# A change to a kernel

A Trainium2 kernel in raw Bass. Each change is traced through the code before it is run; then its result is given, and at the end why.

## The inputs

From the reference program:

~~~python
D_MODEL = 2048
BATCH = 1
SEQ = 512
DEPTH = 1
DEC_BATCH = 8
DEC_SEQ = 1
PAST_LEN = 256
PAGE_SIZE = 128
HEAD_DIM = 64
N_HEADS = 16
D_ATTN = N_HEADS * HEAD_DIM
D_CONV = D_MODEL - D_ATTN
CONV_W = 3
DIL_STEPS = 128
DILATIONS = (1, 4, 16)
WINDOWS = tuple(DIL_STEPS * d for d in DILATIONS)
W_MAX = max(WINDOWS)
N_BUCKETS = 32
MAX_EXACT = N_BUCKETS // 2
MAX_DIST = W_MAX
D_FF = ((8 * D_MODEL + 2) // 3 + 255) // 256 * 256
D_PLE = 256
EPS = 1e-6
SPLITS = [D_ATTN, 2 * D_ATTN, 3 * D_ATTN, 3 * D_ATTN + D_CONV, 3 * D_ATTN + 2 * D_CONV]
D_IN = 3 * D_ATTN + 3 * D_CONV
kernel_name = "hymba_dilated_swa_shortconv_step"
_drawn_inputs = setup_inputs
def setup_inputs(seed: int = 0) -> dict:
    key = jax.random.key(seed)
    ks = jax.random.split(key, 24)
    f32 = jnp.float32
    nrm = lambda k, shape, s=1.0: jax.random.normal(k, shape, f32) * s
    gain = lambda k, shape: 1.0 + 0.05 * jax.random.normal(k, shape, f32)
    L_buf = min(W_MAX, PAST_LEN)
    return {
        "x_prompt": nrm(ks[0], (BATCH, SEQ, D_MODEL)),
        "x_sample": nrm(ks[1], (DEC_BATCH, DEC_SEQ, D_MODEL)),
        "p_prompt": nrm(ks[2], (DEPTH, BATCH, SEQ, D_PLE)),
        "p_sample": nrm(ks[3], (DEPTH, DEC_BATCH, DEC_SEQ, D_PLE)),
        "cache_k": nrm(ks[4], (DEPTH, DEC_BATCH, L_buf, N_HEADS, HEAD_DIM)),
        "cache_v": nrm(ks[5], (DEPTH, DEC_BATCH, L_buf, N_HEADS, HEAD_DIM)),
        "state_conv": nrm(ks[6], (DEPTH, DEC_BATCH, CONV_W - 1, D_CONV)),
        "rel_bias": nrm(ks[7], (N_BUCKETS, N_HEADS), 0.5),
        "g_mix": gain(ks[8], (DEPTH, D_MODEL)),
        "w_in": nrm(ks[9], (DEPTH, D_MODEL, D_IN), D_MODEL ** -0.5),
        "q_norm": gain(ks[10], (DEPTH, HEAD_DIM)),
        "k_norm": gain(ks[11], (DEPTH, HEAD_DIM)),
        "conv_w": nrm(ks[12], (DEPTH, CONV_W, D_CONV), CONV_W ** -0.5),
        "g_attn_out": gain(ks[13], (DEPTH, D_ATTN)),
        "g_conv_out": gain(ks[14], (DEPTH, D_CONV)),
        "w_out": nrm(ks[15], (DEPTH, D_ATTN + D_CONV, D_MODEL), (D_ATTN + D_CONV) ** -0.5),
        "g_ffn": gain(ks[16], (DEPTH, D_MODEL)),
        "w_gate": nrm(ks[17], (DEPTH, D_MODEL, D_FF), D_MODEL ** -0.5),
        "w_up": nrm(ks[18], (DEPTH, D_MODEL, D_FF), D_MODEL ** -0.5),
        "w_down": nrm(ks[19], (DEPTH, D_FF, D_MODEL), D_FF ** -0.5),
        "g_ple": gain(ks[20], (DEPTH, D_MODEL)),
        "w_ple_gate": nrm(ks[21], (DEPTH, D_MODEL, D_MODEL), D_MODEL ** -0.5),
        "w_ple_proj": nrm(ks[22], (DEPTH, D_PLE, D_MODEL), D_PLE ** -0.5),
    }
def setup_inputs(seed=0):
    import zlib
    import numpy as np
    out = dict(_drawn_inputs(seed))
    spreads = {}
    factors = {'g_ple': 21.502}
    for name, (base, spread) in spreads.items():
        noise = np.random.default_rng([zlib.crc32(name.encode()), seed]).standard_normal(out[name].shape)
        drawn = base * np.exp(spread * noise) if base else spread * noise
        out[name] = __import__('jax').numpy.asarray(drawn.astype(out[name].dtype))
    for name, factor in factors.items():
        out[name] = (out[name] * factor).astype(out[name].dtype)
    return out
~~~

## The kernel

This version passes the check below. Parts that the changes do not touch are left out, as marked.

~~~python
from contextlib import ExitStack
import numpy as np
import concourse.bass as bass
from concourse import mybir
F32 = mybir.dt.float32
F32R = mybir.dt.float32r
ALU = mybir.AluOpType
ACT = mybir.ActivationFunctionType
X = mybir.AxisListType.X
P = 128
D_MODEL, SEQ, DEC, PAST = 2048, 512, 8, 256
HEADS, HD = 16, 64
# ... lines 13 to 17 left out
EPS = 1e-6
MASKED = -1e30
T = SEQ + DEC
HALF = T // 2
KT = D_MODEL // P
KA = D_ATTN // P
KC = D_CONV // P
QB = SEQ // P
# ... lines 26 to 35 left out
KCACHE = PAST // P
# ... lines 37 to 45 left out
G_UNITS = 7 * PAIRS
U_D = U_G + G_UNITS
# ... lines 48 to 56 left out
T_GATE = T_PLE + KT
ROWS = dict(mix=0, ffn=KT, ple=2 * KT, attn=3 * KT, conv=3 * KT + KA, taps=3 * KT + KA + KC)
# ... lines 59 to 74 stand in the diff
def bucket_table():
    dist = SEQ - 1 - np.arange(BIAS_W)
# ... lines 77 to 89 left out
class Span:
    def __init__(self, first, per=0, turn=0):
        assert first % HILO == 0 and per % HILO == 0
        self.first, self.per, self.turn = first, per, turn
    def count(self, u):
        return self.turn * self.per + (self.first + u + 1)
    def landed(self, u):
        first = self.first - G_UNITS if self.first >= U_D else self.first
        return self.turn * (16 * self.per // RAW) + 16 * ((first + u) // RAW + 1)
def build(nc, x_prompt, x_sample, p_prompt, p_sample, cache_k, cache_v, state_conv, rel_bias, g_mix,
# ... lines 100 to 111 left out
    def sem(name):
        return ctx.enter_context(nc.semaphore(name))
# ... lines 114 to 118 left out
    cols = sb("cols", [P, N_ROWS])
    ident = sb("ident", [P, P])
    ones = sb("ones", [P, P])
    rstd = sb("rstd", [P, T])
    gsq = sb("gsq", [P, T])
    tmp = sb("tmp", [P, 4, T])
# ... lines 125 to 129 left out
    res, act_t, acc_h = tmp[:, 0:2, :], tmp[:, 2, :], tmp[:, 3, :]
    lower = ExitStack()
    slots_a = sb("slots_a", [P, KT // 2, 2, T], F32R, lower)
    hid = sb("hid", [P, KT, T], scope=lower)
# ... lines 134 to 137 left out
    acc_conv, acc_attn = sums[:, 0, :], sums[:, 1, :]
    rstd_attn = acc_conv
    mix = ExitStack()
# ... lines 141 to 157 left out
    kv = sb("kv", [P, DEC * KCACHE, P], scope=mix)
# ... lines 159 to 165 left out
    p_cols = sb("p_cols", [P, 3, 2 * DEC], scope=mix)
# ... lines 167 to 169 left out
    x_nat = sb("x_nat", [P, QB, D_MODEL], scope=start)
    xs_nat = sb("xs_nat", [DEC, D_MODEL], scope=start)
# ... lines 172 to 191 left out
    last = ExitStack()
# ... lines 193 to 208 left out
    after = ExitStack()
# ... lines 210 to 219 left out
    def mixed(t):
        return (slots_c if t < KT // 2 else slots_a)[:, t % (KT // 2), :, :]
# ... lines 222 to 234 left out
    aux = ctx.enter_context(nc.psum_tensor("aux", [P, 4, 512], F32))
    BANK_S, BANK_D, BANK_T, BANK_O = range(4)
    def halves(tile):
        return tile.rearrange("p (h t) -> p h t", h=2)
    def bank(at):
# ... lines 240 to 248 stand in the diff
    s_unit = sem("unit_multiplied")
    s_read = sem("product_read")
    s_x = sem("operand_tile_split")
    s_xhi = sem("operand_hi_written")
    l_rows, l_xs, l_table, l_state = sem("rows_landed"), sem("xs_landed"), sem("table_landed"), sem("state_landed")
    l_x = [sem(f"x_landed{g}") for g in range(PIECES)]
    l_mix = sem("mix_gain_landed")
    s_const, s_tr0, s_cp0, s_xt = sem("constants"), sem("start_transposed"), sem("start_copied"), sem("xt_copied")
    s_xsq, s_vk = sem("x_squared"), sem("first_vk_scaled")
# ... lines 258 to 260 left out
    s_sq, s_ssq, s_root, s_inv = sem("squared"), sem("heads_summed"), sem("root_ready"), sem("inverse_ready")
# ... lines 262 to 265 left out
    s_ident, s_sqs, s_zero, s_pad = (sem("identity_cleared"), sem("squares_step"), sem("squares_cleared"),
# ... lines 267 to 273 left out
    l_kc, l_vc, l_row = sem("cached_k_landed"), sem("cached_v_landed"), sem("row_bias_landed")
    s_qb, s_mul, s_key, s_str, s_row, s_sexp, s_pc, s_spv, s_out = (
# ... lines 276 to 284 stand in the diff
    l_f = [sem(f"hidden_landed{c}") for c in range(CHUNKS)]
# ... lines 286 to 295 left out
    FIRST = Span(0)
    block = ctx.enter_context(nc.Block())
    @block.sync
    def _(sp):
        def load(at, u, w, k0, nk, col, width=P):
            if not (at.first + u < RAW):
                sp.wait_ge(s_wlo, at.count(u) - RAW)
                sp.sem_inc(s_freed, 1)
# ... lines 304 to 316 stand in the diff
            with sp.Fori(0, 2) as i:
# ... lines 318 to 328 left out
        def block_pair(i, first=False, last=False):
# ... lines 330 to 349 left out
        block_pair(0, first=True)
# ... lines 351 to 394 left out
    def _(pe):
        mm = nc.tensor.matmul
        def unit(at, u, operand, tiles, slot, first, last, ready=None, between=None):
            pe.wait_ge(s_wlo, at.count(u))
            for n, kt in enumerate(tiles):
# ... lines 400 to 409 left out
                for h in range(2):
                    mm(acc[:, slot, h, 0:HALF], w_h, x[:, 1, h * HALF:(h + 1) * HALF], start=False, stop=False)
                for h in range(2):
                    done = mm(acc[:, slot, h, 0:HALF], w_l, x[:, 0, h * HALF:(h + 1) * HALF], start=False, stop=end)
# ... lines 414 to 420 stand in the diff
            mm(out, hi, rlo, start=False, stop=False)
            return mm(out, lo, rhi, start=False, stop=end)
        def attention(a, g):
            if g in (3, 5, 7, 9):
                pair_of = (g - 3) // 2
                q0 = pair_of % 2 * 2
                if pair_of == 0:
# ... lines 428 to 476 left out
            if g == 7:
                pe.wait_ge(s_row, 5 * a + 5)
                mm(aux[:, BANK_D, KCACHE * 2 * DEC:(KCACHE + 1) * 2 * DEC], ones[0:2 * DEC, :], new_diag[:, :],
                   start=True, stop=True)
                for t in range(KCACHE):
# ... lines 482 to 506 stand in the diff
                pe.wait_ge(s_read, 6 * j + 3)
                nc.tensor.transpose(aux[0:DEC, BANK_O, 0:P], v_t[:, SEQ:T], ident[:, :])
                for b in range(QB):
# ... lines 510 to 515 stand in the diff
                nc.tensor.transpose(aux[0:DEC, BANK_O, P:2 * P], k_t[:, SEQ:T], ident[:, :])
                nc.tensor.transpose(aux[0:DEC + 2, BANK_O, 2 * P:3 * P], u_t[:, SEQ:SEQ + 2 + DEC], ident[:, :])
                for b in range(QB):
                    done = nc.tensor.transpose(aux[:, BANK_T, b * P:(b + 1) * P], k_t[:, b * P:(b + 1) * P], ident[:, :])
                done.then_inc(s_nat, 1)
        def pair(at, j, a):
            for g in range(PAIR_UNITS):
                n = g // 2
                if a is None and g == 1:
                    small_inputs()
                if g % 2 == 0 and (a is not None or n >= 2):
                    pe.wait_ge(s_read, 6 * j + (n - 1))
                if a is None and g == 2:
                    pe.wait_ge(s_cp0, 5)
                unit(at, g, mixed, range(g % 2 * KU, (g % 2 + 1) * KU), n % 2, g % 2 == 0, g % 2 == 1,
                     (s_x, g * KU + 1) if a is None and g < 2 else None,
# ... lines 532 to 539 stand in the diff
        def transpose_x(t):
            if t % XP == 0:
                pe.wait_ge(l_x[t // XP], 16)
            if t >= 4:
                pe.wait_ge(s_xt, t - 3)
# ... lines 545 to 576 left out
        at = Span(U_CONV)
        for i in range(KT):
            pe.wait_ge(s_read, T_CONV + i - 1)
            unit(at, i, mixed, range(KC), i % 2, True, True, (s_x, KT + 1) if i == 0 else None)
            if i == 0:
                pe.wait_ge(s_sqs, SQ_CONV)
                pe.wait_ge(s_root, 2 * KA)
                pe.wait_ge(s_natsb, 5 * KA)
                mm(aux[:, BANK_D, 0:HALF], ones[:, :], acc_conv[:, 0:HALF], start=True, stop=True)
                mm(aux[:, BANK_O, 0:HALF], ones[:, :], acc_conv[:, HALF:T], start=True, stop=True).then_inc(s_nsum, 1)
            if i == 1:
                pe.wait_ge(s_nroot, N_CONV)
            if 1 <= i <= PAIR_UNITS:
                attention(KA - 1, i - 1)
            if i == 14:
                pe.wait_ge(s_sqs, SQ_ATTN)
                spread_sum(ones, acc_attn).then_inc(s_nsum, 1)
        with pe.Fori(0, 4) as i:
# ... lines 595 to 610 left out
        def gate_up(at, it, r, fresh=False):
            first = fresh and r == 0
# ... lines 613 to 618 left out
            for u in range(7):
# ... lines 620 to 634 left out
                begun = first and u in (0, 1, 3)
# ... lines 636 to 642 stand in the diff
        with pe.Fori(1, PAIRS // TURN) as it:
# ... lines 644 to 682 left out
        at = Span(U_PLE)
# ... lines 684 to 726 left out
    def _(act):
        on = nc.scalar.activation
        def split(at, u, width=UNIT):
# ... lines 730 to 733 left out
        def root_of(tile, width):
            return on(halves(tile[:, :]), aux_sum, ACT.Sqrt, bias=EPS, scale=1.0 / width)
        def attention(a, g):
            if 1 <= g <= 8:
                c = g - 1
                w = (c % QB + 1) * P
                act.wait_ge(s_pt, 8 * a + (c + 1))
                if c >= 2:
                    act.wait_ge(s_pv, 4 * a + c // 2)
                on(pthi[:, 0:c % QB + 1, c % 2, :], aux[:, BANK_T, 0:w].rearrange("p (k f) -> p k f", f=P), ACT.Copy
                   ).then_inc(s_pthi, 1)
            if g <= 7:
                w = (g % QB + 1) * P
                act.wait_ge(s_nmax, 8 * a + (g + 1))
                on(prob[:, g % 2, 0:w], prob[:, g % 2, 0:w], ACT.Exp, bias=stats[:, 0:1],
                   accum_out=stats[:, 1:2]).then_inc(s_exp, 1)
            if g == 5:
                act.wait_ge(s_row, 5 * a + 2)
                on(row[:, :], row[:, :], ACT.Exp, bias=row_stats[:, 0:1], accum_out=row_stats[:, 1:2]
                   ).then_inc(s_sexp, 1)
        def q_hi(j, fresh=False):
            act.wait_ge(s_qk, 2 * j + 2)
            if fresh:
                act.wait_ge(d_spill, 64)
            on(q_both[0][0:HD, :], q_t[0:HD, 0:SEQ], ACT.Copy)
            on(q_both[1][HD:P, :], q_t[HD:P, 0:SEQ], ACT.Copy).then_inc(s_qkhi, 1)
        def heads(j, a, g, last):
            if g == 7:
                if a is not None:
# ... lines 763 to 769 stand in the diff
                root_of(qk_rstd, HD).then_inc(s_root, 1)
                act.wait_ge(s_read, 6 * j + 3)
                on(sq[:, :], q_t[:, :], ACT.Square).then_inc(s_sq, 1)
# ... lines 773 to 779 left out
                for e in range(2):
# ... lines 781 to 789 stand in the diff
                    act.wait_ge(d_k, 16 * j)
                    act.wait_ge(d_small, 64 * j)
                on(v_nat[:, :, :], aux[:, BANK_T, :].rearrange("p (b f) -> p b f", b=QB), ACT.Copy).then_inc(s_natsb, 1)
                on(small_nat[0:DEC, 0, :], aux[0:DEC, BANK_O, 0:P], ACT.Copy).then_inc(s_natsb, 1)
                if a is not None:
# ... lines 795 to 802 stand in the diff
                    act.wait_ge(d_k, 16 * j)
                act.wait_ge(d_v, 16 * j + 16)
                act.wait_ge(s_v2, j + 1)
                on(k_nat[:, :, :], aux[:, BANK_T, :].rearrange("p (b f) -> p b f", b=QB), ACT.Copy).then_inc(s_natsb, 1)
                on(small_nat[0:DEC, 1, :], aux[0:DEC, BANK_O, P:2 * P], ACT.Copy).then_inc(s_natsb, 1)
                on(small_nat[0:DEC + 2, 2, :], aux[0:DEC + 2, BANK_O, 2 * P:3 * P], ACT.Copy).then_inc(s_natsb, 1)
        def pair(at, j, a, last=False):
            for g in range(PAIR_UNITS):
# ... lines 811 to 817 stand in the diff
                if last and g == 10:
                    act.wait_ge(s_unit, U_CONV - 1)
                    for c in range(KC - 1):
                        act.wait_ge(s_conv, c + 1)
                        conv_hi(c)
        def conv_hi(c):
            operand_hi(c, hid[:, KA + c, :], ROWS["conv"] + c).then_inc(s_xhi, 1)
        def operand_hi(m, source, gain):
# ... lines 826 to 832 stand in the diff
        act.wait_ge(s_tr0, 1)
# ... lines 834 to 854 stand in the diff
        on(bias_sb.rearrange("h (a w) -> h a w", a=2), acc[0:HEADS, 1, :, 0:BIAS_W // 2], ACT.Copy).then_inc(s_cp0, 1)
        pair(FIRST, 0, None)
# ... lines 857 to 859 left out
        at = Span(U_CONV)
# ... lines 861 to 903 left out
        def parts_hi(p):
# ... lines 905 to 910 left out
            on(hi[:, n, 6, :], parts[p % 2][:, 3, :], ACT.Copy, scale=-1.0).then_inc(s_xphi, 1)
        for i in range(KT):
# ... lines 913 to 916 left out
            if i % 2 == 1 and i // 2 < EARLY + 2:
# ... lines 918 to 923 stand in the diff
            if p + 2 < KP2:
                half_scaled(p + 2)
        def gate_up(at, it, r, fresh=False, last=False):
            i = it * 2 + r // 2
            gate_set = tmp[:, r // 2 * 2:r // 2 * 2 + 2, :]
            first = fresh and r == 0
# ... lines 930 to 988 left out
        for c in range(1, CHUNKS):
# ... lines 990 to 994 left out
            with act.Fori(0, KT // 2) as i:
# ... lines 996 to 998 left out
                for b in range(2):
                    split(at, HILO + 2 + b)
                    if c == CHUNKS - 1:
                        m = i * 2 + b
                        act.wait_ge(s_read, i * 2 + (T_PLE - KT + b + 1))
                        on(slots_b[:, bass.ds(m + 1, 1), 0, :].squeeze(1), hid[:, m, :], ACT.Copy,
                           scale=cols[:, bass.ds(m + ROWS["ple"], 1)]).then_inc(s_xhi, 1)
# ... lines 1006 to 1013 left out
        def gate(i, stored, last_turn=False):
# ... lines 1015 to 1039 left out
    def _(dve):
        V = nc.vector
        def split(at, u, width=UNIT):
# ... lines 1043 to 1045 left out
        def scaled(out, slot, by):
            return V.tensor_tensor(halves(out), acc_of(slot), halves(by[:, :]), ALU.mult)
        def operand_lo(m, source, gain):
            return V.scalar_tensor_tensor(mixed(m)[:, 1, :], source, cols[:, gain:gain + 1],
                                          mixed(m)[:, 0, :].bitcast(F32), ALU.mult, ALU.subtract)
        def attention(a, g):
            if 1 <= g <= 8:
                c = g - 1
                w = (c % QB + 1) * P
                dve.wait_ge(s_pthi, 8 * a + (c + 1))
                V.tensor_tensor(ptlo[:, 0:c % QB + 1, c % 2, :], aux[:, BANK_T, 0:w].rearrange("p (k f) -> p k f", f=P),
                                pthi[:, 0:c % QB + 1, c % 2, :].bitcast(F32), ALU.subtract).then_inc(s_pt2, 1)
            if g == 5 or g == 9:
                e = (g - 5) // 4
                dve.wait_ge(s_pv, 4 * a + 2 * (e + 1))
                V.tensor_copy(hid[e * HD:(e + 1) * HD, a, 0:SEQ], aux[e * HD:(e + 1) * HD, BANK_O, :]).then_inc(s_o, 1)
# ... lines 1062 to 1103 left out
            if g == 6:
# ... lines 1105 to 1107 left out
                V.tensor_scalar(row[:, :], row[:, :], row_stats[:, 2:3], None, ALU.mult).then_inc(s_row, 1)
                dve.wait_ge(s_row, 5 * a + 4)
                V.tensor_scalar(new_diag[:, :], ident[0:2 * DEC, 0:2 * DEC], row[:, PAST:PAST + 1], None,
                                ALU.mult).then_inc(s_row, 1)
# ... lines 1112 to 1135 stand in the diff
                rows, others = slice(e * HD, (e + 1) * HD), slice((1 - e) * HD, (2 - e) * HD)
                done = V.tensor_tensor(q_both[e][others, :], q_t[rows, 0:SEQ], q_both[e][rows, :].bitcast(F32),
                                       ALU.subtract)
            done.then_inc(s_qk2, 1)
        def v_lo(j):
            dve.wait_ge(s_vhi, j + 1)
            V.tensor_tensor(vlo[:, :, :], v_nat[:, :, :], vhi[:, :, :].bitcast(F32), ALU.subtract).then_inc(s_v2, 1)
# ... lines 1143 to 1148 stand in the diff
                dve.wait_ge(s_ninv, N_X)
                dve.wait_ge(s_read, 2)
                for tile in (v_t, k_t):
                    V.tensor_tensor(tile[:, :], tile[:, :], rstd[:, :], ALU.mult).then_inc(s_vk, 1)
# ... lines 1153 to 1158 stand in the diff
            if g == 3:
                dve.wait_ge(s_unit, 12 * j + 4)
                if a is None:
                    V.tensor_copy(halves(k_t[:, :]), acc_of(1)).then_inc(s_read, 1)
                else:
                    dve.wait_ge(s_nat, 2 * j)
                    scaled(k_t[:, :], 1, rstd).then_inc(s_read, 1)
            if g == 5:
# ... lines 1167 to 1169 left out
                scaled(q_t[:, :], 0, rstd).then_inc(s_read, 1)
            if g == 7:
# ... lines 1172 to 1174 left out
                scaled(conv[:, :], 1, rstd).then_inc(s_read, 1)
            if g == 9:
                dve.wait_ge(s_unit, 12 * j + 10)
# ... lines 1178 to 1183 stand in the diff
                for e in range(2):
                    rows, others = slice(e * HD, (e + 1) * HD), slice((1 - e) * HD, (2 - e) * HD)
# ... lines 1186 to 1189 left out
            if g == 10:
# ... lines 1191 to 1196 left out
                V.tensor_scalar(conv[:, :], u_t[:, 2:2 + T], tap(2), None, ALU.mult).then_inc(s_tap, 1)
                for n, t in enumerate((1, 0)):
                    dve.wait_ge(s_tap, 5 * j + (2 * n + 1))
                    V.scalar_tensor_tensor(conv[:, 0:SEQ], u_t[:, t:t + SEQ], tap(t), conv[:, 0:SEQ],
                                           ALU.mult, ALU.add).then_inc(s_tap, 1)
# ... lines 1202 to 1209 stand in the diff
                dve.wait_ge(s_read, 6 * j + 6)
                dve.wait_ge(s_tap, 5 * j + 5)
                if a is None:
                    dve.wait_ge(d_spill, 64)
                V.tensor_tensor(hid[:, j + KA, :], conv[:, :], gate_t[:, :], ALU.mult).then_inc(s_conv, 1)
        def norm_head(tile, gain, n):
            dve.wait_ge(s_root, n + 1)
# ... lines 1217 to 1221 left out
        def pair(at, j, a, last=False):
            for g in range(PAIR_UNITS):
                split(at, g + HILO)
                if a is not None:
                    attention(a, g)
                heads(j, a, g, last)
                if last and g == 10:
                    for c in range(KC - 1):
                        conv_lo(c)
        def conv_lo(c):
            dve.wait_ge(s_xhi, KT + c + 1)
            operand_lo(c, hid[:, KA + c, :], ROWS["conv"] + c).then_inc(s_x, 1)
        V.memset(ones[:, :], 1.0).then_inc(s_const, 1)
        V.memset(rel[BUCKETS:BUCKETS + 1, :], 1.0).then_inc(s_const, 1)
        V.memset(acc_conv, 0.0).then_inc(s_const, 1)
        V.memset(acc_attn, 0.0).then_inc(s_const, 1)
        for e in range(2):
            for d in range(2):
                V.memset(headsum[e * HD:(e + 1) * HD, d * HD:(d + 1) * HD], float(e == d)).then_inc(s_const, 1)
                V.memset(half_mask[e * HD:(e + 1) * HD, d:d + 1], float(e == d)).then_inc(s_const, 1)
# ... lines 1242 to 1250 stand in the diff
                split(FIRST, START_SPLITS.index(t))
        dve.wait_ge(s_const, CONSTANTS)
        pair(FIRST, 0, None)
        with dve.Fori(0, KA - 2) as a:
            pair(Span(PAIR_UNITS, PAIR_UNITS, a), a + 1, a)
# ... lines 1256 to 1262 stand in the diff
            if i == 0:
                dve.wait_ge(s_nroot, N_CONV)
                V.reciprocal(rstd[:, :], rstd[:, :]).then_inc(s_ninv, 1)
                dve.wait_ge(s_ninv, N_CONV)
            dve.wait_ge(s_unit, U_CONV + i + 1)
            if i > 0:
                dve.wait_ge(s_h, i)
            scaled(act_t[:, :], i % 2, rstd).then_inc(s_read, 1)
            dve.wait_ge(s_read, T_CONV + i + 1)
            dve.wait_ge(l_res[i % 2], 16 * (i // 2 + 1))
            V.tensor_tensor(hid[:, m, :], act_t[:, :], res[:, i % 2, :], ALU.add).then_inc(s_h, 1)
            if 1 <= i <= PAIR_UNITS:
                attention(KA - 1, i - 1)
            if i < KA - 1 or i == 11:
                t = min(i, KA - 1)
                dve.wait_ge(s_xhi, KT + KC + t + 1)
                operand_lo(KC + t, hid[:, t, :], ROWS["attn"] + t).then_inc(s_x, 1)
            if i == KT - 1:
                dve.wait_ge(s_nroot, N_ATTN)
# ... lines 1282 to 1336 left out
        def parts_lo(p):
            hi, lo, n = x_parts(p)
            g0 = cols[:, ROWS["ffn"] + 2 * p:ROWS["ffn"] + 2 * p + 1]
            g1 = cols[:, ROWS["ffn"] + 2 * p + 1:ROWS["ffn"] + 2 * p + 2]
            dve.wait_ge(s_xphi, p + 1)
# ... lines 1342 to 1348 stand in the diff
            V.scalar_tensor_tensor(lo[:, n, 1:3, :], halves(hid[:, 2 * p + 1, :]), g1, hi[:, n, 1:3, :].bitcast(F32),
                                   ALU.mult, ALU.subtract)
# ... lines 1351 to 1356 stand in the diff
            dve.wait_ge(s_h, m + KT)
            scaled(act_t[:, :], m % 2, rstd_attn).then_inc(s_read, 1)
            dve.wait_ge(s_read, m + (T_ATTN + 1))
            V.tensor_tensor(hid[:, m, :], act_t[:, :], hid[:, m, :], ALU.add).then_inc(s_h, 1)
# ... lines 1361 to 1364 left out
            if m % 2 == 0 and 0 < m <= 2 * EARLY:
# ... lines 1366 to 1371 stand in the diff
                parts_added(p + 2)
        def hidden_last(i, gate_set):
            dve.wait_ge(s_sc, i * 2 + 2)
            dve.wait_ge(s_f, i * 3 + 1)
            V.tensor_tensor(gate_set, gate_set, up_t[:, :, :], ALU.mult).then_inc(s_f, 1)
# ... lines 1377 to 1379 left out
        def gate_up(at, it, r, fresh=False, last=False):
# ... lines 1381 to 1384 left out
            first = fresh and r == 0
# ... lines 1386 to 1507 left out
    def _(pool):
        G = nc.gpsimd
        def apart():
            pool.sem_inc(s_passed, 1)
        def add_squares(total, tile, before):
            pool.wait_ge(s_sqs, before)
            G.tensor_tensor(gsq[:, :], tile, tile, ALU.mult).then_inc(s_sqs, 1)
            pool.wait_ge(s_sqs, before + 1)
            G.tensor_tensor(total, total, gsq[:, :], ALU.add).then_inc(s_sqs, 1)
# ... lines 1517 to 1528 left out
        def attention(a):
            load_values(a)
            pool.wait_ge(s_row, 5 * a + 1)
            apart()
            load_bias(a + 1)
            pool.wait_ge(s_spv, a + 1)
            apart()
            load_keys(a + 1)
            pool.wait_ge(s_biased, 8 * a + 8)
            apart()
            load_skew(a + 1)
            pool.wait_ge(s_o, 2 * a + 2)
            pool.wait_ge(s_out, 4 * a + 4)
            add_squares(acc_attn, hid[:, a, :], 4 * a + (SQ_X + 2))
# ... lines 1543 to 1562 left out
        G.affine_select(out=ident[:, :], in_=ident[:, :], compare_op=ALU.not_equal, fill=1.0, base=0,
                        pattern=[[-1, P]], channel_multiplier=1).then_inc(s_const, 1)
        def gains(name, count, source):
            first = ROWS[name] - KT
            pool.dma_start(gain_rows[first:first + count, :], source).then_inc(l_rows, 16)
# ... lines 1568 to 1572 left out
        for name, norm in (("q", q_norm), ("k", k_norm)):
            for e in range(2):
                pool.dma_start(gain_rows[ROWS[name] - KT:ROWS[name] - KT + 1, e * HD:(e + 1) * HD], norm
                               ).then_inc(l_rows, 16)
# ... lines 1577 to 1589 stand in the diff
        def store_skew(first, last):
            shifted = bias_dram[first:last, P - 1:P - 1 + SEQ]
            shifted = bass.AP(tensor=shifted.tensor, offset=shifted.offset,
                              ap=[[BIAS_W, last - first], [-1, P], [1, SEQ]])
            pool.dma_start(skew_dram[first:last], shifted).then_inc(d_skew, 16)
        store_skew(0, 2)
        for e in range(2):
            rows = bias_dram[e:HEADS:2, PAST - 1:PAST - 1 + ROW_W]
            pool.dma_start(row_dram[:, :, e, :], rows.unsqueeze(1).broadcast_to([KA, DEC, ROW_W])).then_inc(d_rows, 16)
        load_keys(0)
        pool.wait_ge(d_rows, 32)
# ... lines 1601 to 1609 stand in the diff
            pool.dma_start(xt_dram[:, n * 4:(n + 1) * 4, :], hid[:, n * 4:(n + 1) * 4, :]).then_inc(d_spill, 16)
# ... lines 1611 to 1623 left out
        for i in range(KT):
            if i < 2:
                pool.wait_ge(s_conv, KC)
            else:
                pool.wait_ge(s_h, i - 1)
# ... lines 1629 to 1631 left out
            if i == 12:
# ... lines 1633 to 1640 stand in the diff
        for m in range(KT):
# ... lines 1642 to 1648 stand in the diff
            pool.dma_start(f_dram[:, bass.ds(i * 2, 2), 0, :], sig_t[:, :, :]).then_inc(d_fhi, 16)
            pool.dma_start(f_dram[:, bass.ds(i * 2, 2), 1, :], tmp[:, 2 * s:2 * s + 2, :]
# ... lines 1651 to 1653 left out
        def corner(it, r):
            tile = tmp[:, r // 2 * 2, 0:HALF] if r % 2 == 0 else up_t[:, 0, 0:HALF]
            pool.wait_ge(s_cp, it * 8 + (2 * r + 2))
            G.tensor_tensor(tile, tile, q1_t, ALU.add).then_inc(s_c11, 1)
# ... lines 1658 to 1671 left out
        for m in range(2, KT):
            pool.wait_ge(s_h, 2 * KT + m - 1)
            load_residual(m)
        pool.wait_ge(s_h, 3 * KT)
        pool.wait_ge(d_flo[1], 16 * (PAIRS // 4))
# ... lines 1677 to 1683 stand in the diff
        with pool.Fori(0, KT // 2) as i:
# ... lines 1685 to 1714 left out
~~~

## The check

Each version is built for the chip and then run in the instruction-level simulator with its race detector on. The run must end, and the outputs must be finite and agree with the reference within bounds. A version can fail by a data race, a semaphore race, a deadlock, NaN or inf, wrong values, a read of memory that it has not written, or a refusal by the build. The simulator fills memory that was never written with NaN and refuses most reads of bytes that still belong to an earlier tile.

## Change 1, to the kernel above

~~~diff
--- before.py
+++ after.py
@@ -59,16 +59,16 @@
 ROWS["q"] = ROWS["taps"] + 3 * KC
 ROWS["k"] = ROWS["q"] + 1
 N_ROWS = ROWS["k"] + 1
-SQ_X = KT
+SQ_X = 0
 SQ_CONV = SQ_X + 2 * (KC + KA - 1)
 SQ_ATTN = SQ_X + 2 * (KC + KA)
-SQ_FFN = SQ_ATTN + 2 * KT
+SQ_FFN = SQ_ATTN
 SQ_PLE = SQ_FFN + 2 * KT
 N_X, N_CONV, N_ATTN, N_FFN, N_PLE = range(1, 6)
 CONSTANTS = 13
 PIECES = 8
 XP = KT // PIECES
-START_SPLITS = (2, 5, 9, 12)
+START_SPLITS = (2, 8, 13, 15)
 X_OF = (0, 3, 1, 4, 5, 6, 2)
 Z_, X_, Y_, W_ = (0, 0), (0, 1), (1, 0), (1, 1)
 BANK_OF = (Z_, X_, Z_, Y_, W_, X_, Y_)
@@ -240,9 +240,11 @@
         return acc[:, at[0], at[1], 0:HALF]
     def pair_of(tile):
         return tile.rearrange("p n (h t) -> p n h t", h=2)
+    x_trash = tmp.rearrange("p a t -> p (a t)")[:, 0:D_MODEL]
     def acc_of(slot):
         return acc[:, slot, :, 0:HALF]
-    aux_sum = aux[:, BANK_S:BANK_D + 1, 0:HALF]
+    aux_sum = (aux.rearrange("p b f -> p (b f)")[:, 0:2 * (1024 - HALF)]
+               .rearrange("p (h t) -> p h t", h=2)[:, :, 0:HALF])
     landed = [sem(f"unit_landed{i}") for i in range(RAW)]
     s_whi = sem("weights_hi_written")
     s_wlo = sem("weights_split")
@@ -276,9 +278,11 @@
         sem("q_spread"), sem("keys_times_q"), sem("key_scores"), sem("samples_transposed"),
         sem("row_step"), sem("row_exponentials"), sem("prob_columns"), sem("cached_values_weighted"),
         sem("sample_step"))
+    s_wv = sem("cached_values_times_prob")
     s_nsum, s_nroot, s_ninv = sem("norm_summed"), sem("norm_root"), sem("norm_rstd")
     l_res = [sem(f"residual_landed{i}") for i in range(2)]
     s_h = sem("h_tile_summed")
+    s_hsq, s_hsum = sem("h_tile_squared"), sem("h_squares_added")
     s_sig, s_f, s_fhi = sem("sigmoid"), sem("hidden_step"), sem("hidden_hi")
     d_h = [sem(f"h_stored{g}") for g in range(4)]
     d_fhi, d_flo = sem("hidden_hi_stored"), [sem(f"hidden_lo_stored{i}") for i in range(2)]
@@ -304,13 +308,22 @@
             sp.dma_start(wraw[:, u % RAW, 0:nk * width].rearrange("p (k m) -> p k m", k=nk),
                          w[k0 * P:(k0 + nk) * P, bass.ds(col, width)].rearrange("(k p) m -> p k m", p=P)
                          ).then_inc(landed[u % RAW], 16)
-        def pair(at, j):
+        def load_x(g):
+            at_g = slice(g * XP * P, (g + 1) * XP * P)
+            sp.dma_start(x_nat[:, :, at_g], x_prompt[0, :, at_g].rearrange("(b p) f -> p b f", p=P)
+                         ).then_inc(l_x[g], 16)
+        def pair(at, j, first=False):
             for n, kind in enumerate(KINDS):
                 load(at, 2 * n, w_in, 0, KU, j * P + kind)
+                if first and n == 0:
+                    load_x(4)
+                    load_x(5)
                 load(at, 2 * n + 1, w_in, KU, KU, j * P + kind)
-        sp.dma_start(x_nat[:, :, 0:XP * P], x_prompt[0, :, 0:XP * P].rearrange("(b p) f -> p b f", p=P)
-                     ).then_inc(l_x[0], 16)
-        pair(FIRST, 0)
+                if first and n == 0:
+                    load_x(6)
+                    load_x(7)
+        load_x(0)
+        pair(FIRST, 0, first=True)
         with sp.Fori(0, KA - 1) as a:
             pair(Span(PAIR_UNITS, PAIR_UNITS, a), a + 1)
         for part, m0 in enumerate((KT // 2, 0)):
@@ -414,7 +427,7 @@
             done.then_inc(s_unit, 1)
         def spread_sum(lhs, tile):
             for h in range(2):
-                done = mm(aux[:, BANK_S + h, 0:HALF], lhs[:, :], tile[:, h * HALF:(h + 1) * HALF], start=True, stop=True)
+                done = mm(aux_sum[:, h, :], lhs[:, :], tile[:, h * HALF:(h + 1) * HALF], start=True, stop=True)
             return done
         def products(out, hi, lo, rhi, rlo, begin, end):
             mm(out, hi, rhi, start=begin, stop=False)
@@ -482,25 +495,24 @@
                     done = nc.tensor.transpose(aux[:, BANK_D, t * 2 * DEC:(t + 1) * 2 * DEC],
                                                row[:, t * P:(t + 1) * P], ident[0:2 * DEC, 0:2 * DEC])
                 done.then_inc(s_str, 1)
-            if g == 8:
-                pe.wait_ge(s_pc, a + 1)
-                pe.wait_ge(l_vc, 16 * a + 16)
+            if g == 9:
+                pe.wait_ge(s_wv, 3 * a + 3)
                 for b in range(DEC):
-                    for t in range(KCACHE):
-                        done = mm(aux[:, BANK_D, 2 * b:2 * b + 2], kv[:, KCACHE * b + t, :],
-                                  p_cols[:, t, 2 * b:2 * b + 2], start=t == 0, stop=t == KCACHE - 1)
+                    done = mm(aux[:, BANK_D, b:b + 1], kv[:, KCACHE * b, :], ones[:, 0:1], start=True, stop=True)
                 done.then_inc(s_spv, 1)
         def heads(j, a, g):
-            if g == 9:
+            if g == 8:
                 if a is not None:
                     pe.wait_ge(s_biased, 8 * a + 8)
-                    pe.wait_ge(s_out, 4 * a + 4)
+                else:
+                    pe.wait_ge(s_nroot, N_X)
                 pe.wait_ge(s_sq, 2 * j + 1)
                 spread_sum(headsum, sq).then_inc(s_ssq, 1)
-            if g == 10:
+            if g == 9:
                 pe.wait_ge(s_root, 2 * j + 1)
                 pe.wait_ge(s_sq, 2 * j + 2)
                 spread_sum(headsum, sq).then_inc(s_ssq, 1)
+            if g == 10:
                 if a is not None:
                     pe.wait_ge(s_pt2, 8 * a + 8)
                     pe.wait_ge(s_o, 2 * a + 2)
@@ -510,6 +522,8 @@
                     done = nc.tensor.transpose(aux[:, BANK_T, b * P:(b + 1) * P], v_t[:, b * P:(b + 1) * P], ident[:, :])
                 done.then_inc(s_nat, 1)
             if g == 11:
+                if a is not None:
+                    pe.wait_ge(s_out, 4 * a + 2)
                 pe.wait_ge(s_natsb, 5 * j + 2)
                 pe.wait_ge(s_qk, 2 * j + 1)
                 pe.wait_ge(s_u, j + 1)
@@ -532,8 +546,12 @@
                      transpose_later if a is None and g == 0 else None)
                 if a is None and g == 4:
                     pe.wait_ge(s_xt, KT)
-                    pe.wait_ge(s_sqs, SQ_X)
-                    spread_sum(ones, acc_attn).then_inc(s_nsum, 1)
+                    pe.wait_ge(s_xsq, QB + 1)
+                    for b in range(QB):
+                        nc.tensor.transpose(aux[:, BANK_S, b * P:(b + 1) * P], gsq[:, b:b + 1].broadcast_to([P, P]),
+                                            ident[:, :])
+                    nc.tensor.transpose(aux[:, BANK_D, 0:DEC], gsq[0:DEC, QB:QB + 1].broadcast_to([DEC, P]),
+                                        ident[0:DEC, 0:DEC]).then_inc(s_nsum, 1)
                 if a is not None:
                     attention(a, g)
                 heads(j, a, g)
@@ -636,7 +654,7 @@
                 done = triples(w, u, range(EARLY if begun else 0, KP2), ready=begun)
                 done.then_inc(s_unit, 1)
                 if first and u == 1:
-                    pe.wait_ge(s_sqs, SQ_FFN)
+                    pe.wait_ge(s_hsum, KT - 1)
                     spread_sum(ones, acc_h).then_inc(s_nsum, 1)
         for r in range(TURN):
             gate_up(Span(U_G), 0, r, fresh=True)
@@ -763,7 +781,7 @@
                     act.wait_ge(s_ssq, 2 * j)
                 act.wait_ge(s_read, 6 * j + 3)
                 on(sq[:, :], k_t[:, :], ACT.Square).then_inc(s_sq, 1)
-            if g == 9:
+            if g == 8:
                 act.wait_ge(s_ssq, 2 * j + 1)
                 if a is not None:
                     act.wait_ge(s_qk, 2 * j)
@@ -781,9 +799,12 @@
                     rows = slice((1 - e) * HD, (2 - e) * HD)
                     done = on(k_hi2[rows, e, :], k_t[e * HD:(e + 1) * HD, 0:SEQ], ACT.Copy)
                 done.then_inc(s_khi2, 1)
-            if g == 10:
+            if g == 9:
                 act.wait_ge(s_ssq, 2 * j + 2)
                 root_of(qk_rstd, HD).then_inc(s_root, 1)
+                if not last:
+                    q_hi(j, a is None)
+            if g == 10:
                 act.wait_ge(s_nat, 2 * j + 1)
                 if a is not None:
                     act.wait_ge(d_v, 16 * j)
@@ -795,8 +816,6 @@
                     act.wait_ge(s_pv, 4 * a + 4)
                 act.wait_ge(s_natsb, 5 * j + 1)
                 on(vhi[:, :, :], v_nat[:, :, :], ACT.Copy).then_inc(s_vhi, 1)
-                if not last:
-                    q_hi(j, a is None)
             if g == 11:
                 act.wait_ge(s_nat, 2 * j + 2)
                 if a is not None:
@@ -811,7 +830,9 @@
                 split(at, g + HILO)
                 if a is None and g == 4:
                     act.wait_ge(s_nsum, N_X)
-                    root_of(rstd, D_MODEL).then_inc(s_nroot, 1)
+                    on(rstd[:, 0:SEQ], aux[:, BANK_S, :], ACT.Sqrt, bias=EPS, scale=1.0 / D_MODEL)
+                    on(rstd[:, SEQ:T], aux[:, BANK_D, 0:DEC], ACT.Sqrt, bias=EPS, scale=1.0 / D_MODEL
+                       ).then_inc(s_nroot, 1)
                 if a is not None:
                     attention(a, g)
                 heads(j, a, g, last)
@@ -826,7 +847,7 @@
             return on(mixed(m)[:, 0, :], source, ACT.Copy, scale=cols[:, gain:gain + 1])
         act.dma_start(mix_rows[:, :], g_mix[0].rearrange("(t p) -> t p", p=P)).then_inc(l_mix, 16)
         act.dma_start(xs_nat[:, :], x_sample[:, 0, :]).then_inc(l_xs, 16)
-        for g in range(1, PIECES):
+        for g in range(1, PIECES // 2):
             at_g = slice(g * XP * P, (g + 1) * XP * P)
             act.dma_start(x_nat[:, :, at_g], x_prompt[0, :, at_g].rearrange("(b p) f -> p b f", p=P)
                           ).then_inc(l_x[g], 16)
@@ -834,21 +855,25 @@
         on(cols[:, 0:KT], acc[:, 1, 1, 0:KT], ACT.Copy).then_inc(s_cp0, 1)
         act.wait_ge(s_tr0, 2)
         on(hid[:, :, SEQ:T], acc[:, 1, 0, 0:KT * DEC].rearrange("p (t b) -> p t b", b=DEC), ACT.Copy).then_inc(s_cp0, 1)
-        def square_x(t):
-            if t >= 4:
-                act.wait_ge(s_sqs, t - 3)
+        def x_hi(t):
             act.wait_ge(s_xt, t + 1)
-            on(tmp[:, t % 4, :], hid[:, t, :], ACT.Square).then_inc(s_xsq, 1)
+            operand_hi(t, hid[:, t, :], ROWS["mix"] + t).then_inc(s_xhi, 1)
         for t in range(KT):
             act.wait_ge(s_tr0, t + 3)
             on(hid[:, t, 0:SEQ], aux[:, t % 4, :], ACT.Copy).then_inc(s_xt, 1)
             if t == 0:
                 act.wait_ge(s_cp0, 2)
             else:
-                square_x(t - 1)
+                x_hi(t - 1)
             if t in START_SPLITS:
                 split(FIRST, START_SPLITS.index(t))
-        square_x(KT - 1)
+        x_hi(KT - 1)
+        for b in range(QB):
+            if b > 0:
+                act.wait_ge(s_xsq, b)
+            on(x_trash, x_nat[:, b, :], ACT.Square, accum_out=gsq[:, b:b + 1]).then_inc(s_xsq, 1)
+        act.wait_ge(s_xsq, QB)
+        on(x_trash[0:DEC, :], xs_nat[:, :], ACT.Square, accum_out=gsq[0:DEC, QB:QB + 1]).then_inc(s_xsq, 1)
         act.wait_ge(s_tr0, KT + 3)
         on(cols[:, KT:N_ROWS], acc[:, 1, 1, 384:384 + N_ROWS - KT], ACT.Copy).then_inc(s_cp0, 1)
         on(state_t[:, :, :], acc[:, 1, 0, 384:512].rearrange("p (t b) -> p t b", t=KC), ACT.Copy).then_inc(s_cp0, 1)
@@ -918,6 +943,10 @@
                 half_scaled(i // 2)
             if i % 2 == 0 and 0 < i <= 2 * EARLY:
                 parts_hi(i // 2 - 1)
+            act.wait_ge(s_h, KT + i + 1)
+            if i > 1:
+                act.wait_ge(s_hsum, i - 1)
+            on(acc_h if i == 0 else gsq[:, :], hid[:, i, :], ACT.Square).then_inc(s_hsq, 1)
         act.wait_ge(s_unit, U_G)
         for p in range(EARLY, KP2):
             parts_hi(p)
@@ -1112,24 +1141,35 @@
             if g == 7:
                 dve.wait_ge(s_str, 2 * a + 2)
                 V.tensor_copy(p_cols.rearrange("p t c -> p (t c)"), aux[:, BANK_D, 0:3 * 2 * DEC]).then_inc(s_pc, 1)
+                dve.wait_ge(s_pc, a + 1)
+                dve.wait_ge(l_vc, 16 * a + 16)
+                for t in range(KCACHE):
+                    V.tensor_tensor(cached(t), cached(t), p_cols[:, t, :].rearrange("p (b e) -> p b e", b=DEC)
+                                    .unsqueeze(3).broadcast_to([P, DEC, 2, HD]), ALU.mult).then_inc(s_wv, 1)
+                dve.wait_ge(s_wv, 3 * a + 2)
+                V.tensor_tensor(cached(0), cached(0), cached(1), ALU.add).then_inc(s_wv, 1)
             if g == 8:
-                dve.wait_ge(s_pc, a + 1)
                 V.tensor_tensor(out_s[:, :, :], qkv_s[:, 2, :].unsqueeze(2).broadcast_to([P, DEC, 2]),
                                 p_cols[:, KCACHE, :].rearrange("p (b e) -> p b e", b=DEC), ALU.mult).then_inc(s_out, 1)
+            if g == 10:
                 dve.wait_ge(s_out, 4 * a + 1)
                 dve.wait_ge(s_spv, a + 1)
                 V.tensor_tensor(out_s[:, :, :], out_s[:, :, :],
-                                aux[:, BANK_D, 0:2 * DEC].rearrange("p (b e) -> p b e", b=DEC), ALU.add).then_inc(s_out, 1)
+                                aux[:, BANK_D, 0:DEC].unsqueeze(2).broadcast_to([P, DEC, 2]), ALU.add).then_inc(s_out, 1)
                 dve.wait_ge(s_out, 4 * a + 2)
                 for e in range(2):
                     V.tensor_copy(hid[e * HD:(e + 1) * HD, a, SEQ:T], out_s[e * HD:(e + 1) * HD, :, e]).then_inc(s_out, 1)
+        def cached(t):
+            return kv.rearrange("p (b t) (e d) -> p t b e d", t=KCACHE, e=2)[:, t, :, :, :]
         def keys_times_q(e):
             part = kv.rearrange("p (b t) f -> p b t f", t=KCACHE)[:, 4 * e:4 * e + 4, :, :]
             return V.tensor_tensor(part, part, aux[:, BANK_D, :].rearrange("p (b f) -> p b f", b=4)
                                    .unsqueeze(2).broadcast_to([P, 4, KCACHE, P]), ALU.mult)
-        def norm_q(j):
+        def norm_q(j, a):
             norm_head(q_t, ROWS["q"], 2 * j + 1)
             V.tensor_copy(qkv_s[:, 0, :], q_t[:, SEQ:T]).then_inc(s_cols, 1)
+            if a is not None:
+                dve.wait_ge(s_out, 4 * a + 1)
             V.tensor_copy(qkv_s[:, 2, :], v_t[:, SEQ:T]).then_inc(s_cols, 1)
             dve.wait_ge(s_qkhi, 2 * j + 2)
             for e in range(2):
@@ -1143,6 +1183,7 @@
         def heads(j, a, g, last):
             if a is None and g == 5:
                 dve.wait_ge(d_bias, 16)
+                dve.wait_ge(s_xsq, QB + 1)
                 V.memset(u_t[:, 0:2], 0.0).then_inc(s_pad, 1)
                 dve.wait_ge(s_nroot, N_X)
                 V.reciprocal(rstd[:, :], rstd[:, :]).then_inc(s_ninv, 1)
@@ -1153,6 +1194,7 @@
             if g == 1:
                 dve.wait_ge(s_unit, 12 * j + 2)
                 if a is None:
+                    dve.wait_ge(s_xsq, 1)
                     V.tensor_copy(halves(v_t[:, :]), acc_of(0)).then_inc(s_read, 1)
                 else:
                     scaled(v_t[:, :], 0, rstd).then_inc(s_read, 1)
@@ -1178,6 +1220,9 @@
                 scaled(gate_t[:, :], 0, rstd).then_inc(s_read, 1)
                 dve.wait_ge(s_read, 6 * j + 5)
                 V.tensor_tensor(u_t[:, 2:2 + T], conv[:, :], gate_t[:, :], ALU.mult).then_inc(s_u, 1)
+                if not last:
+                    norm_q(j, a)
+            if g == 8:
                 norm_head(k_t, ROWS["k"], 2 * j)
                 V.tensor_copy(qkv_s[:, 1, :], k_t[:, SEQ:T]).then_inc(s_cols, 1)
                 dve.wait_ge(s_qkhi, 2 * j + 1)
@@ -1202,8 +1247,6 @@
                     V.scalar_tensor_tensor(conv[:, SEQ:T], old[:, :, t], tap(t), conv[:, SEQ:T],
                                            ALU.mult, ALU.add).then_inc(s_tap, 1)
                 v_lo(j)
-                if not last:
-                    norm_q(j)
             if g == 11:
                 dve.wait_ge(s_unit, 12 * j + 12)
                 scaled(gate_t[:, :], 1, rstd).then_inc(s_read, 1)
@@ -1242,9 +1285,6 @@
         for t in range(KT):
             if t == 0:
                 dve.wait_ge(s_cp0, 2)
-            dve.wait_ge(s_xt, t + 1)
-            gain = cols[:, ROWS["mix"] + t:ROWS["mix"] + t + 1]
-            V.tensor_scalar(mixed(t)[:, 0, :], hid[:, t, :], gain, None, ALU.mult).then_inc(s_xhi, 1)
             dve.wait_ge(s_xhi, t + 1)
             operand_lo(t, hid[:, t, :], ROWS["mix"] + t).then_inc(s_x, 1)
             if t in START_SPLITS:
@@ -1256,7 +1296,7 @@
         pair(Span((KA - 1) * PAIR_UNITS), KA - 1, KA - 2, last=True)
         at = Span(U_CONV)
         conv_lo(KC - 1)
-        norm_q(KA - 1)
+        norm_q(KA - 1, KA - 2)
         for i in range(KT):
             m = (KA + i) % KT
             split(at, i + HILO)
@@ -1342,7 +1382,7 @@
             if p >= EARLY:
                 stored = 7 * HALF * (p - EARLY + 1) - 1
                 dve.wait_ge(d_h[stored // (4 * T)], 16)
-                dve.wait_ge(s_sqs, SQ_ATTN + 2 * (stored // T) + 1)
+                dve.wait_ge(s_hsq, stored // T + 1)
                 dve.wait_ge(s_xp, p)
             V.scalar_tensor_tensor(lo[:, n, 0, :], hid[:, 2 * p, 0:HALF], g0, hi[:, n, 0, :].bitcast(F32),
                                    ALU.mult, ALU.subtract)
@@ -1351,6 +1391,11 @@
             V.tensor_tensor(lo[:, n, 3:6, :], parts[p % 2][:, 0:3, :], hi[:, n, 3:6, :].bitcast(F32), ALU.subtract)
             V.scalar_tensor_tensor(lo[:, n, 6, :], parts[p % 2][:, 3, :], -1.0, hi[:, n, 6, :].bitcast(F32),
                                    ALU.mult, ALU.subtract).then_inc(s_xp, 1)
+        def square_added(m):
+            dve.wait_ge(s_hsq, m + 1)
+            if m > 1:
+                dve.wait_ge(s_hsum, m - 1)
+            V.tensor_tensor(acc_h, acc_h, gsq[:, :], ALU.add).then_inc(s_hsum, 1)
         dve.wait_ge(s_ninv, N_ATTN)
         for m in range(KT):
             dve.wait_ge(s_unit, m + (U_ATTN + 1))
@@ -1366,6 +1411,9 @@
                 parts_lo(m // 2 - 1)
             if m % 2 == 1 and m // 2 < EARLY + 2:
                 parts_added(m // 2)
+            if m > 1:
+                square_added(m - 1)
+        square_added(KT - 1)
         for p in range(EARLY, KP2):
             parts_lo(p)
             if p + 2 < KP2:
@@ -1577,13 +1625,6 @@
         pool.dma_start(state_nat[:, :], state_conv[0].rearrange("b t c -> (b t) c")).then_inc(l_state, 16)
         pool.dma_start(rel[0:BUCKETS, :], rel_bias).then_inc(l_table, 16)
         pool.dma_start(table_sb[:, :], table).then_inc(l_table, 16)
-        for t in range(KT):
-            pool.wait_ge(s_xsq, t + 1)
-            if t > 0:
-                pool.wait_ge(s_sqs, t)
-            else:
-                pool.wait_ge(s_const, CONSTANTS)
-            G.tensor_tensor(acc_attn, acc_attn, tmp[:, t % 4, :], ALU.add).then_inc(s_sqs, 1)
         pool.wait_ge(s_cp0, 5)
         pool.dma_start(bias_dram, bias_sb[:, :]).then_inc(d_bias, 16)
         pool.wait_ge(d_bias, 16)
@@ -1601,9 +1642,8 @@
         load_bias(0)
         pool.wait_ge(d_skew, 16)
         load_skew(0)
+        pool.wait_ge(s_const, CONSTANTS)
         pool.wait_ge(s_nsum, N_X)
-        G.memset(acc_attn, 0.0).then_inc(s_zero, 1)
-        pool.wait_ge(s_zero, 1)
         pool.wait_ge(s_xt, KT)
         for n in range(4):
             pool.wait_ge(s_unit, 4 + n)
@@ -1633,8 +1673,6 @@
                 pool.wait_ge(s_o, 2 * KA)
                 pool.wait_ge(s_out, 4 * KA)
                 add_squares(acc_attn, hid[:, KA - 1, :], SQ_CONV)
-        G.memset(acc_h, 0.0).then_inc(s_zero, 1)
-        pool.wait_ge(s_zero, 2)
         pool.wait_ge(d_v, 16 * KA)
         pool.wait_ge(d_k, 16 * KA)
         pool.wait_ge(d_small, 64 * KA)
@@ -1642,7 +1680,6 @@
             pool.wait_ge(s_h, m + (KT + 1))
             if m % 4 == 3:
                 pool.dma_start(h_dram[:, m - 3:m + 1, :], hid[:, m - 3:m + 1, :]).then_inc(d_h[m // 4], 16)
-            add_squares(acc_h, hid[:, m, :], m * 2 + SQ_ATTN)
         def store_hidden(i, s):
             pool.wait_ge(s_f, i * 3 + 3)
             apart()
@@ -1677,7 +1714,7 @@
         pool.dma_start(p_nat[:, :, :], p_prompt[0, 0].rearrange("(b p) f -> p b f", p=P)).then_inc(l_p, 16)
         pool.dma_start(ps_nat[:, :], p_sample[0, :, 0, :]).then_inc(l_p, 16)
         G.memset(acc_h, 0.0).then_inc(s_zero, 1)
-        pool.wait_ge(s_zero, 3)
+        pool.wait_ge(s_zero, 1)
         with pool.Fori(0, KT) as m:
             pool.wait_ge(s_read, m + (T_PLE - KT + 1))
             add_squares(acc_h, hid[:, m, :], m * 2 + SQ_FFN)
~~~

### Trace

1. Hunks in order.
- Constants: `SQ_X` becomes 0, `SQ_FFN = SQ_ATTN`, `START_SPLITS` becomes (2, 8, 13, 15).
- `x_trash` aliases `tmp`; `aux_sum` is re-laid in `aux`.
- New semaphores `s_wv`, `s_hsq`, `s_hsum`.
- SP loads x pieces 0 and 4 to 7; ACT loads pieces 1 to 3.
- `spread_sum` writes `aux_sum[:, h, :]`.
- PE sample values move to g 9 (`kv` against `ones[:, 0:1]`, BANK_D). Head sums move to g 8 and 9; a new `s_out` wait stands at g 11.
- PE norm of x becomes broadcast transposes of `gsq` into BANK_S and BANK_D.
- PE ffn norm waits on `s_hsum`.
- ACT roots move to g 8 and 9, `q_hi` to g 9; `x_hi`; Squares with `accum_out` into `gsq`; h Squares into `acc_h` or `gsq`.
- DVE weights `kv`, adds the sample sum at g 10, moves `norm_q` and the k norm, gains `s_xsq` waits and `square_added`.
- Pool loses the x squares, two memsets and the h squares; `s_zero` count falls to 1.

2. Where does `aux_sum` lie? T = 520, HALF = 260, so the slice is 2 × 764 = 1528 columns. Half 0 is columns 0 to 259, in bank 0 (BANK_S). Half 1 is 764 to 1023, which is columns 252 to 511 of bank 1 (BANK_D). Each matmul output stays within one bank. BANK_D columns 0 to 251 are now clear of the sums, though the bank is shared.

3. x loading. Pieces 0 to 7 each get one DMA and one `l_x[g]`. The SP loads sit beside units 0 and 1 and add no wait. `transpose_x` still waits on `l_x[t // XP]` at 16.

4. Squares of x. `x_hi(15)` waits for `s_xt` 16, after all transposed pieces, so `x_nat` has landed before the first Square. The Squares chain on `s_xsq` 1 to 4, and the fifth brings it to 5 = QB + 1. PE waits for 5 before reading `gsq[:, 0:4]` and `gsq[0:8, 4]`, all written. Transposing a column broadcast along the free dimension gives `out[i, p] = gsq[p, b]`, token b·128 + p. The Trainium skill does not say whether a step-0 operand is accepted by a transpose. The new DVE waits on `s_xsq` 1 and 5 suggest that `v_t` and `u_t` overlap `x_nat`; the allocations are left out.

5. BANK_S and BANK_D at g 4 of the first pair. PE waits for `s_xt` 16, so ACT's copies out of `aux[:, t % 4, :]` are done. ACT's two Sqrt ops end in `s_nroot` 1, and PE's g 8 head sum now waits `s_nroot, N_X` when `a is None`. The first Sqrt carries no increment of its own; the ACT queue is strict FIFO, and `q_hi` signals a pair of ops in the same way.

6. `s_sqs` counts. Mix phase: 2 × (8 + 7) = 30 = `SQ_CONV`, then 32 = `SQ_ATTN`. With the h squares gone, the ple loop starts at 32 = `SQ_FFN`. `acc_attn` keeps its first memset, and Pool now waits on `s_const, CONSTANTS` before using it. One `s_zero` increment remains and the wait is 1. The counts agree.

7. New h squares. ACT at trip i waits `s_h` 17 + i. Trip 0 writes `acc_h`, trips 1 to 15 write `gsq`, and trip i > 1 waits `s_hsum` i − 1. DVE calls `square_added(m - 1)` for m = 2 to 15 and then 15, which gives 15 increments; PE waits for 15. `square_added(1)` waits `s_hsq` 2, covering both operands. At i = 2 ACT waits `s_hsum` 1, produced in DVE trip 2, which needs only ACT trip 1. At i = 15 it waits 14, from DVE trip 15.

8. Is `gsq` free at ACT trip 1? Pool's last `add_squares(acc_attn, …, SQ_CONV)` ends at `s_sqs` 32. PE waits for 32 at i == 14, which leads to `s_ninv` N_ATTN, which DVE waits on before any `s_h` ≥ 17. The earlier Pool squares follow `pool.wait_ge(s_nsum, N_X)`, hence PE's reads of `gsq`. `acc_h` was last written as `x_trash`, long before. In `parts_lo`, `s_hsq` ≥ `stored // T + 1` means ACT has read that `hid` tile.

9. Sample values. DVE at g 7 waits `s_pc` and `l_vc`, multiplies `cached(0)` and `cached(1)` (shape [128, 8, 2, 64]) to reach 3a + 2, and adds to reach 3a + 3. PE at g 9 sums over partitions into column b. DVE at g 10 waits `s_spv` and broadcasts the column over e; row half e takes `out_s[..., e]`. The arithmetic matches. The output is one fp32 column wide, and the Trainium skill states no minimum. Pool's `load_keys(a + 1)` waits on `s_spv` a + 1.

10. BANK_D at g 8. PE dropped `s_out, 4a + 4`. Does the head sum into BANK_D 252 to 511 race DVE's g 7 copy of BANK_D 0 to 47 into `p_cols`? The Trainium skill, "PSUM — Partial Sum Buffer", says that disjoint columns of one bank still collide across engines. PE's printed waits in `heads` at g 8 are `s_biased` 8a + 8 and `s_sq` 2j + 1. At g 8, n = 4, so PE also waits `s_read` 6j + 3, from DVE g 5. The unit waits on `s_wlo`, from the DVE `split` at g − HILO, and HILO is left out. The DVE lines that increment `s_biased` are left out too. Score c = 7 most likely falls at g 6 or 7, since ACT's exp for c = g waits on `s_nmax`. Those lines stand before the `g == 7` copy in DVE's `attention`, so `s_biased` 8a + 8 precedes the copy rather than covering it. PE's hidden attention code at g 8 transposes probabilities for c = 7 and needs exp 7; ACT's copy for c = g − 1 at g 8 implies the transposes come at g 7 or 8. No printed wait covers `s_pc` a + 1: the old `pe.wait_ge(s_pc, a + 1)` at g 8 was removed, and `s_wv` is awaited only at g 9.

11. BANK_D at g 9. PE writes columns 0 to 7 after `s_wv` alone, in `attention`, before `heads` waits `s_root` 2j + 1. ACT's g 8 root reads `aux_sum`, both banks. Is it done? DVE's `s_wv` comes from g 7, before its g 8 wait on that root. PE's hidden block `g in (3, 5, 7, 9)` needs `s_pt2` for c = 7, DVE g 8, behind `s_pthi` from ACT's `attention` at g 8, which precedes ACT's `heads` g 8 root. The unit at g 9 waits `s_wlo` from split g 9 − HILO, earlier. So by the printed lines PE's column write is unordered against ACT's root read in the same bank.

12. BANK_D at g 10. DVE reads columns 0 to 7 after `s_spv`. PE's g 9 head sum and ACT's g 9 root touch the bank as well. DVE ran `norm_q` at g 9, waiting on `s_root` 2j + 2, so both are finished. In the last pair `norm_q` is skipped, but the accesses remain byte-disjoint.

13. Byte overlaps. Steps 10 and 11 involve columns 0 to 47 against 252 to 511: no shared byte. `keys_times_q` reads all of BANK_D at earlier steps, ahead of `s_biased` 8a + 8 on the DVE queue in lines left out. `norm_q` waits `s_out` 4a + 1 before overwriting `qkv_s[:, 2, :]`. PE's g 11 wait on `s_out` guards the next pair's BANK_D use. `out_s` at g 8 relies on the g 7 `s_pc` wait.

14. Weighing. Counts, values and first writes close, and no wait cycle appeared. Two accesses stay open on the printed lines: the g 8 head sum against the `p_cols` copy, and the g 9 column matmuls against ACT's root, both on one bank with no printed ordering from the first full attention pair on. A bank conflict counts as a race in this check. Hidden waits could close either, and a refusal of the broadcast transpose would come earlier but is unsupported. The forecast is a PSUM bank race on BANK_D.

Verdict before the run: it fails with a data race (chance of passing: 42 in 100).

### Result

The version failed with a data race.

~~~text
PsumBankConflict: PSUM bank conflict (core 0): PE WRITE(aux) and the earlier DVE READ(aux) both use PSUM bank 5, partitions 0-31, and nothing orders them: the earlier instruction is DVE instruction #138 and engine PE is only synchronized with DVE instructions through #137.
Prior Instruction I-8845 : DVE TensorCopy wait:S[samples_transposed]>=R[DVE_tmp_8704] out=[dt.float32@p_cols_set:[[48, 128], [1, 48]]] in=[dt.float32@aux_set+512:[[2048, 128], [1, 48]]]  update:S[prob_columns]++1
Current Instruction I-2272 :  PE Matmult out=[dt.float32@aux_set+764:[[2048, 128], [1, 260]]] in=[dt.float32@tmp_set+1300:[[2080, 128], [1, 260]], dt.float32@headsum_set:[[128, 128], [1, 128]]] start_tensor_calc=True stop_tensor_calc=True tile_size=(128, 128) tile_position=(0, 0)  update:S[heads_summed]++1
~~~

## Trying a fix

Step 10 found it: DVE's `p_cols` copy reads `aux_set+512`, 48 columns of BANK_D, while PE's g 8 head sum writes 260 at `aux_set+764` after dropping the `s_pc` wait. Step 11's column matmuls against ACT's g 8 root need `s_root` too, but only inside `pair`, since the last attention has no later root.

~~~diff
--- before.py
+++ after.py
@@ -434,5 +434,5 @@
             mm(out, hi, rlo, start=False, stop=False)
             return mm(out, lo, rhi, start=False, stop=end)
-        def attention(a, g):
+        def attention(a, g, j=None):
             if g in (3, 5, 7, 9):
                 pair_of = (g - 3) // 2
@@ -498,4 +498,6 @@
             if g == 9:
                 pe.wait_ge(s_wv, 3 * a + 3)
+                if j is not None:
+                    pe.wait_ge(s_root, 2 * j + 1)
                 for b in range(DEC):
                     done = mm(aux[:, BANK_D, b:b + 1], kv[:, KCACHE * b, :], ones[:, 0:1], start=True, stop=True)
@@ -505,4 +507,5 @@
                 if a is not None:
                     pe.wait_ge(s_biased, 8 * a + 8)
+                    pe.wait_ge(s_pc, a + 1)
                 else:
                     pe.wait_ge(s_nroot, N_X)
@@ -554,5 +557,5 @@
                                         ident[0:DEC, 0:DEC]).then_inc(s_nsum, 1)
                 if a is not None:
-                    attention(a, g)
+                    attention(a, g, j)
                 heads(j, a, g)
         def transpose_x(t):
~~~

The head sum now follows the copy whose increment is `s_pc` a + 1, and the column matmuls follow ACT's first root. The copy needs PE only through g 7, and that root needs PE only through g 8, as far as printed, so no wait cycle is expected. DVE's g 10 read in the last pair skips `norm_q`; it likely follows ACT's g 9 root through the weight split. That left-out wait, or another bank conflict, is the remaining risk. Chance of passing: 80 in 100.

The patched version passed the check.

The pass confirms that the four hunks together clear the reported conflict and expose no other in the simulator; the patched version was not run on a chip. The `s_pc` wait cures the reported fault. The `s_root` wait, which no run tested alone, is not proven needed. The last attention does have a later root, that of the attention norm, behind PE's `spread_sum` at `i == 14`; what it lacks is a head root beside its g 9. The forecast guessed at the left-out wait in DVE's `split`. Given up is any overlap of the head sum with the copy, and of the column matmuls with ACT's first root. The later wait on `s_root` in `heads` at g 9 now repeats the new one unless `a is None`.

## Why change 1 failed

The deciding rule comes from the message and from the Trainium skill, "PSUM — Partial Sum Buffer": two engines on one bank and quadrant collide even on disjoint columns.

In the earlier kernel the head sum stood at g 9, behind `pe.wait_ge(s_pc, a + 1)` in `attention` at g 8 and `pe.wait_ge(s_out, 4 * a + 4)`. The change moved the sum to g 8 and removed both. On a chip, by the same page, an overlap in time raises `PSUM_COLLISION` and the reader mostly gets wrong data.

The trace in hindsight. Step 10 decided it, naming the pair. Step 7's "needs only ACT trip 1" is too narrow: for `EARLY` ≥ 1, DVE trip 2 first runs `parts_lo(0)`, which waits `s_xphi` 1 from `parts_hi(0)` in ACT trip 2; that call stands before ACT's `s_hsum` wait, so no cycle forms.

Step 12's "remain byte-disjoint" closes nothing, since the bank rule ignores bytes. The patched version passed with no wait added there. DVE's g 10 `split` likely gives the order, since ACT runs its own g 10 `split` after its g 9 root; the wait inside is left out.

Step 8's "last written as `x_trash`" is not shown, since the message places `sq` inside `tmp` (offset 1300) and such aliases are left out. Steps 10, 11 and 13 rested on left-out lines; the message confirms that `s_biased` misses the copy. Step 11's second pair was never reported by a run; the patched version orders it with the `s_root` wait. The broadcast transpose of step 4 built and passed in the simulator; on a chip, not run.

To carry over. When an engine's work on a PSUM bank is moved to an earlier step, or re-laid onto disjoint columns of a shared bank, list every other engine's access to that bank in the same quadrants and find the wait, or chain of waits, that orders each one. Waits removed with a moved block may have been guarding the bank as well as the data.
